# A change to a kernel

A Trainium2 kernel in Tile. Each change is traced through the code before it is run; then its result is given, and at the end why.

## The inputs

From the reference program:

~~~python
D_MODEL = 1024
BATCH = 1
SEQ = 256
DEPTH = 2
HEAD_DIM = 64
ROT_DIM = HEAD_DIM // 4
ROPE_THETA = 500000.0
DIL_GROUPS = ((128, 1), (512, 4), (2048, 16))
HEADS_PER_DIL_GROUP = 2
N_HEADS_A = len(DIL_GROUPS) * HEADS_PER_DIL_GROUP
N_HEADS_B = 6
N_HEADS_M = 4
MOBA_BLOCK = 256
MOBA_TOPK = 3
MOBA_Q_CHUNK = 32
N_MEM = 256
D_FF = 4 * D_MODEL
N_BRANCH = 3
WIDTH_A = N_HEADS_A * HEAD_DIM
WIDTH_A_OUT = HEADS_PER_DIL_GROUP * HEAD_DIM
WIDTH_B = N_HEADS_B * HEAD_DIM
WIDTH_M = N_HEADS_M * HEAD_DIM
D_IN = 3 * WIDTH_A + 3 * WIDTH_B + WIDTH_M + N_BRANCH * D_MODEL
RMS_EPS = 1e-6
NEG_INF = -1e30
DEPTH_2 = 1
GRID_W = 64
CTX_LEN = 256
MLA_HEADS = 8
QK_NOPE = 128
QK_ROPE = 64
V_DIM = 128
Q_LORA = 384
KV_LORA = 256
ROPE_BASE = 10000.0
ROPE_PAIRS = QK_ROPE // 4
Q_BLOCK = 128
ATTN_SCALE = (QK_NOPE + QK_ROPE) ** -0.5
MLA_WIDTH = MLA_HEADS * V_DIM
ML_HEADS = 4
ML_INNER = 1024
ML_HEAD_DIM = ML_INNER // ML_HEADS
QKV_BLOCK = 4
QKV_NBLK = ML_INNER // QKV_BLOCK
def setup_inputs(seed=0):
    out = dict(first_inputs(seed))
    for name, value in second_inputs(seed + 1).items():
        if name != "x":
            out[name + "_2"] = value
    return out
def setup_inputs(seed=0):
    import zlib
    import numpy as np
    out = dict(_drawn_inputs(seed))
    spreads = {}
    factors = {'norm_mix': 2.823,
     'norm_mem': 8.0,
     'ctx_2': 3.395,
     'b_mod_2': 3.679,
     'norm1_2': 8.0,
     'q_norm_2': 8.0,
     'w_uq_2': 3.277,
     'kv_norm_2': 8.0,
     'conv_b_2': 8.0,
     'w_gate_2': 2.681,
     'ml_norm_2': 47.966,
     'ml_skip_2': 8.0,
     'norm2_2': 8.0,
     'final_norm_2': 7.953}
    for name, (base, spread) in spreads.items():
        noise = np.random.default_rng([zlib.crc32(name.encode()), seed]).standard_normal(out[name].shape)
        drawn = base * np.exp(spread * noise) if base else spread * noise
        out[name] = jnp.asarray(drawn.astype(out[name].dtype))
    for name, factor in factors.items():
        out[name] = (out[name] * factor).astype(out[name].dtype)
    return out
~~~

## The kernel

This version passes the check below. Parts that the changes do not touch are left out, as marked.

~~~python
from contextlib import ExitStack
import numpy as np
import concourse.bass as bass
import concourse.tile as tile
from concourse import mybir
from concourse._compat import with_exitstack
FT = mybir.dt.float32
FR = mybir.dt.float32r
AF = mybir.ActivationFunctionType
OP = mybir.AluOpType
AX = mybir.AxisListType
PSUM = bass.MemoryType.PSUM
NEG = -1e30
EPS = 1e-6
PIECE = 512
WR = 4
WH = 4
FA = 3.0
FM = 2.0
# ... lines 20 to 26 stand in the diff
HR = 40
HK = 20
KE = {2: (0, 2), 3: (2, 4)}
HQ = 20
LP = (2, 1, 2)
E1 = 3
NP = (2, 6)
NL = 3
MS = 2
LAST = (4, 2, 1, 1)
HP = 40
MR = 8
SH0 = 0.0
SH1 = (0.34, 0.34, 0.34)
SH2 = 0.34
SH3 = 0.2
NG = 1
FX = (2.0, 5.0, 1.0, 4.0)
FL = 2.0
FG = 1.0
FRO = (3.0, 4.0)
FS = (4.0, 0.4, 0.8, 3.0, 1.0)
def shape_constants():
    f = np.float32
    P = 128
    cols, parts = {}, []
    n = 0
    def add(name, a):
        nonlocal n
        a = np.asarray(a, f).reshape(P, -1)
        cols[name] = (n, n + a.shape[1])
        n += a.shape[1]
        parts.append(a)
    q = np.arange(256)[:, None]
    k = np.arange(256)[None, :]
    cau = q >= k
    dil = np.stack([cau & (q - k <= 128), cau & ((q - k) % 4 == 0), cau & ((q - k) % 16 == 0)], 1)
    inv = (1.0 / (f(500000.0) ** (np.arange(0, 16, 2, dtype=f) / f(16)))).astype(f)
    ang = np.arange(256, dtype=f)[:, None] * inv[None]
    inv2 = (f(10000.0) ** (-np.arange(16, dtype=f) / f(16))).astype(f)
    C = np.zeros((64, 256), f)
    S = np.zeros((64, 256), f)
    for h, pos in enumerate((np.repeat(np.arange(4, dtype=f), 64), np.tile(np.arange(64, dtype=f), 4))):
        a = (pos[:, None] * inv2).astype(f).T
        for half in range(2):
            r = slice(h * 32 + half * 16, h * 32 + half * 16 + 16)
            C[r] = np.cos(a)
            S[r] = np.sin(a) * (-1 if half == 0 else 1)
    i = np.arange(P)
    add("ident", np.eye(P))
    add("ones", np.ones((P, P)))
    add("iota", np.tile(np.arange(32) + 1, (P, 1)))
    add("quad", i[:, None] // 32 == np.arange(4)[None])
    add("bdm", i[:, None] // 4 == np.arange(32)[None])
    add("gsum", (i[:, None] % 32) == np.arange(16)[None])
    split = [n]
    add("C2", np.concatenate([C, C]))
    add("S2", np.concatenate([S, S]))
    add("trif", i[:, None] <= i[None])
    add("trib", i[:, None] >= i[None])
    add("mskf", np.where(i[None] <= i[:, None], 0, NEG))
    add("mskb", np.where(i[None] >= i[:, None], 0, NEG))
    split.append(n)
    add("cos", np.cos(ang).reshape(2, P, 8).transpose(1, 0, 2))
    add("sin", np.sin(ang).reshape(2, P, 8).transpose(1, 0, 2))
    add("dil0", np.where(dil[:P, :, :P], 0, NEG))
    add("dil1", np.where(dil[P:], 0, NEG))
    add("cau0", np.where(cau[:P, :P], 0, NEG))
    add("cau1", np.where(cau[P:], 0, NEG))
    return np.ascontiguousarray(np.concatenate(parts, 1)), cols, split
def feat(v):
    v = np.asarray(v, np.float32).reshape(-1)
    return v.reshape(-1, 128).T
def vec_layout():
    sizes = [("g_mix", 16), ("g_mem", 16), ("g_mlp", 16), ("g_fin", 8), ("c", 8), ("cc", 8), ("b_mod", 48),
             ("n1", 8), ("qn", 3), ("kvn", 2), ("cw", 40), ("cb", 8), ("mln", 8), ("mls", 8), ("n2", 8),
             ("fn", 8), ("bg", 16), ("wq4", 32), ("wk4", 32), ("wv4", 32), ("wrt", 128), ("wgt", 24 * 64), ("wqr", 128)]
    cols, n = {}, 0
    for k, s in sizes:
        cols[k] = (n, n + s)
# ... lines 107 to 194 left out
def fused_kernel(ctx: ExitStack, tc: tile.TileContext, I, out):
# ... lines 196 to 202 left out
    wrp = ctx.enter_context(tc.tile_pool(name="wrp", bufs=WR, reuse_waits="tile"))
# ... lines 204 to 251 left out
        t = wrp.tile([128, 2048], FT, tag="wr", name="wr")
# ... lines 253 to 360 left out
        with tc.high_priority(offset=HR):
# ... lines 362 to 368 left out
        with tc.high_priority(offset=HB):
# ... lines 370 to 396 left out
        wkm = wrp.tile([128, 2048], FT, tag="wr", name="wr").rearrange("p (k n) -> p k n", k=8)
# ... lines 398 to 675 left out
        for pre, (S, T), after in units + [(None, (None, None), None)]:
# ... lines 677 to 799 left out
    def modulated(src, rb, sc, sh, tp, emit, eng=None):
# ... lines 801 to 861 left out
        split_x(rope2(kp, tp), *kpe)
        yield None
        o = fl_tile("p6")
        yield from w_stationary(load_w(I["w_in2"][6]), xs, o)
        for k in range(2):
            split_x(o[:, k * 256:(k + 1) * 256], qh[:, 1 + k], ql[:, 1 + k], vc("qn", 1 + k))
            t = tp.tile([128, 256], FT, tag="sq", name="sq", bufs=2)
            A.square(t, o[:, k * 256:(k + 1) * 256])
            V.tensor_tensor(ss, ss, t, op=OP.add)
        yield None
        rqb = tp.tile([128, 256], FT, tag="rb", name="rqb", bufs=2)
        turns = []
        def turn(src, d):
            heads_apart(rope2(src, tp)[:, None, :], d[:, None])
        for c in (2, 0, 1):
            w = load_w(I["w_uq"][c])
            os_ = []
            ob = None if c in QF else wk_tile("uq")
            for hf in range(2):
                o = ob[:, hf * 512:hf * 512 + 512] if ob is not None else fl_tile("uq")
                yield from w_stationary(w[:, :, hf * 256:(hf + 1) * 256], (qh, ql), o)
                os_.append(o)
                if c == 2 and hf == 0:
                    rq = rstd_cols(ss, 384, "q")
                elif c == 2:
                    bcast_rows(rq, rqb)
                elif turns:
                    turn(*turns.pop(0))
            for hf, o in enumerate(os_):
                b = c * 4 + hf * 2
                if c < 2:
                    V.tensor_tensor(qn[b // 2], pair(o), both(rqb), op=OP.mult)
                else:
                    qs = tp.tile([128, 2, 256], FT, tag="qs", name="qs", bufs=2)
                    V.tensor_tensor(qs, pair(o), both(rqb), op=OP.mult)
                    turns += [(qs[:, m], qp[b - 8 + m]) for m in range(2)]
            yield None
    def gate_weights(wg, tp):
        V.memset(wg, 0.0)
        w = tp.tile([128, nv - nvw], FT, tag="yh", name="wgt")
        nc.sync.dma_start(out=w, in_=I["vecs"][:, nvw:])
        t = w[:, :1536].rearrange("p (f k c) -> p f k c", f=24, k=4)
        for i, n in enumerate(("wq4", "wk4", "wv4")):
            u = t[:, i * 8:(i + 1) * 8]
            G.tensor_tensor(u, u, vc(n, 0, 32).rearrange("p (f k) -> p f k", k=4)[:, :, :, None].to_broadcast(
                [128, 8, 4, 16]), op=OP.mult)
            yield
        for i in (0, 2):
            V.tensor_reduce(wg[:, 8 * (i // 2):8 * (i // 2) + 8, 0:16], t[:, i * 8:(i + 1) * 8].rearrange(
                "p f k c -> p f c k"), axis=AX.X, op=OP.add)
            yield
        u = w[:, 1536:].rearrange("p (f i k) -> p f i k", f=8, i=4)
        V.tensor_tensor(u, u, vc("wk4", 0, 32).rearrange("p (f k) -> p f k", k=4)[:, :, None, :].to_broadcast(
            [128, 8, 4, 4]), op=OP.mult)
        V.tensor_reduce(vc("wq4", 0, 32).rearrange("p (f i) -> p f i", i=4), u, axis=AX.X, op=OP.add)
        yield
        s = t[:, 0:8, 0]
        V.tensor_reduce(s, t[:, 8:16].rearrange("p f k c -> p f c k"), axis=AX.X, op=OP.add)
        V.tensor_tensor(s, s, wg[:, 0:8, 0:16], op=OP.add)
        V.tensor_scalar(wg[:, 0:8, 0:16], s, 0.5, None, op0=OP.mult)
    def ml_features(xs, xc, kT, vex, gp, wg, tp, before=()):
        xm = tp.tile([128, 8, 260], FT, tag="xm", name="xm")
        V.memset(xm[:, :, 0:2], 0.0)
        V.memset(xm[:, :, 258:260], 0.0)
        def conv(j):
            for k in (2 * j, 2 * j + 1):
                pre = tp.tile([128, 256], FT, tag="pre", name="pre", bufs=2)
                A.activation(pre, xm[:, k, 0:256], AF.Identity, scale=vc("cw", k), bias=vc("cb", k))
                for w in range(1, 5):
                    V.scalar_tensor_tensor(pre, xm[:, k, w:w + 256], vc("cw", w * 8 + k), pre, op0=OP.mult,
                                           op1=OP.add)
                th = tp.tile([128, 256], FT, tag="cth", name="cth", bufs=2)
                A.activation(th, pre, AF.Tanh, scale=0.5)
                V.scalar_tensor_tensor(xc[:, k], th, 1.0, pre, op0=OP.add, op1=OP.mult)
        for j in range(4):
            o = fl_tile("xm")
            yield from w_stationary(load_w(I["w_in2"][j]), xs, o)
            A.copy(xm[:, 2 * j:2 * j + 2, 2:258], pair(o))
            if CV[j] is not None:
                conv(CV[j])
# ... lines 942 to 948 stand in the diff
            return b
        def per_token(o, n, src, f):
            for j in range(2):
                b = diagonal(n, f, j)
                for t in range(2):
                    c0 = t * 256 + j * 128
                    mm(o[:, c0:c0 + 128], src[:, f + j, t * 128:(t + 1) * 128], b, j == 0 and t == 0, True)
        def per_feature(o, n, f):
            for j in range(2):
                mm(o[:, j * 256:(j + 1) * 256], diagonal(n, f, j), xc[:, f + j], j == 0, True)
        def tokens(o):
            return o[:, 0:512].rearrange("p (t n) -> p t n", t=2)
        def products(f):
            o = acc_tile("bd")
            per_token(o, "wv4", xm[:, :, 2:258], f)
            with tc.high_priority(offset=HQ):
                V.tensor_copy(vex[:, :, f // 2], tokens(o))
            o = fl_tile("bd")
            per_feature(o, "wq4", f)
            with tc.high_priority(offset=HQ):
                A.activation(kT[:, f:f + 2], pair(o), AF.Copy, scale=1.0 / 64)
            for j in range(2):
                for i, rhs in enumerate((xc[:, f + j], xm[:, f + j, 2:258])):
                    g = 2 * j + i
                    mm(og[32 * g:32 * g + 32, 0:256], wg[:, i * 8 + f + j], rhs, f == 0, f == 6)
        drain(before)
        for f in (0, 2, 4, 6):
            products(f)
            if CV[4 + f // 2] is not None:
                conv(CV[4 + f // 2])
            yield 2.6
            yield None
        A.copy(gp[-1], og[:, 0:256])
    def gates_per_token(gp, gt):
        ps = acc_tile("gtm")
        for t in range(2):
            mm(ps[:, t * 16:(t + 1) * 16], gp[:, t * 128:(t + 1) * 128], cv("gsum"), t == 0, True)
        V.tensor_tensor(gt[:, :, 0:8], ps[:, 0:32].rearrange("p (t c) -> p t c", t=2)[:, :, 0:8],
                        vc("bg", 0, 8)[:, None, :].to_broadcast([128, 2, 8]), op=OP.add)
        for t in range(2):
            V.tensor_tensor(gt[:, 1 - t, 8:16], ps[:, t * 16 + 8:t * 16 + 16], vc("bg", 8, 8), op=OP.add)
    def log_gates(gt, gc, tp):
        g4 = gt.rearrange("p t (d i h) -> p t d i h", d=2, i=2)
        fv, iv = g4[:, :, :, 1, :], g4[:, :, :, 0, :]
        lf = tp.tile([128, 2, 2, 4], FT, tag="lf", name="lf")
        mn = tp.tile([128, 2, 2, 4], FT, tag="mn", name="mn")
        A.activation(lf, fv, AF.Abs)
        A.activation(lf, lf, AF.Exp, scale=-1.0)
        A.activation(lf, lf, AF.Ln, bias=1.0)
        V.tensor_scalar(mn, fv, 0.0, None, op0=OP.min)
        V.tensor_tensor(lf, mn, lf, op=OP.subtract)
        yield 0.3
        yield None
        ps = acc_tile("cum")
        cum = ps[:, 0:16].rearrange("p (t d h) -> p t d h", t=2, d=2)
        mm(cum[:, :, 0], cv("trif"), lf[:, :, 0], True, True)
        mm(cum[:, :, 1], cv("trib"), lf[:, :, 1], False, True)
        mm(ps[:, 16:32], ones, lf.rearrange("p t d h -> p (t d h)"), False, True)
        V.tensor_copy(gc[:, 1:3], ps[:, 0:32].rearrange("p (x t c) -> p x t c", x=2, t=2))
        V.tensor_tensor(gc[:, 0].rearrange("p t (d h) -> p t d h", d=2), iv,
                        gc[:, 1].rearrange("p t (d h) -> p t d h", d=2), op=OP.subtract)
        yield 0.5
    def rows(gc, t):
        ar = wk_tile("arow")
        for j in range(8):
            p = (t, 1 - t)[j // 4]
            across(ar[:, j * 128:(j + 1) * 128], gc[:, 0, p, j:j + 1], j % 4 == 0)
        return ar.rearrange("p (j s) -> p j s", j=8)
    def context_rows(gc, ca):
        ps = wk_tile("amax")
        PE.transpose(ps[0:16, 0:128], gc[:, 0].rearrange("p t j -> p (t j)"), ident)
        am = sm.tile([16, 1], FT, tag="amax", name="amax", bufs=1)
        V.tensor_reduce(am, ps[0:16, 0:128], axis=AX.X, op=OP.max)
        yield 0.2
        yield None
        mm(ps[:, 512:528], am.to_broadcast([16, 128]), ident[0:16, 0:16], True, True)
        V.tensor_copy(gc[:, 3], ps[:, 512:528].rearrange("p (t j) -> p t j", t=2))
        for t in range(2):
            ar = rows(gc, t)
            first, second = slice(4 * t, 4 * t + 4), slice(4 - 4 * t, 8 - 4 * t)
# ... lines 1029 to 1204 left out
                    V.tensor_scalar(p[:, i], p[:, i], den[:, i:i + 1], None, op0=OP.mult)
                return p
            def T(p):
                if t == 0:
                    PT[j] = tp.tile([128, 2, 4, 256], FT, tag="PTl", name="PTl", bufs=PTL)
                w = wk_tile("ptl")
                for i in range(2):
                    for kt in range(4):
                        c0 = (i * 4 + kt) * 128
                        PE.transpose(w[:, c0:c0 + 128], p[:, i, kt * 128:(kt + 1) * 128], ident)
                A.copy(PT[j][:, :, :, ts_], w.rearrange("p (i k n) -> p i k n", i=2, k=4))
            return S, T
        def pv(j):
            F.need(gens[j])
            o = acc_tile("pvl")
            for i in range(2):
                for kt in range(4):
                    mm(o[:, i * 256:(i + 1) * 256], vt[kt // 2][j][:, kt % 2, i * 128:(i + 1) * 128], PT[j][:, i, kt],
                       i == 0 and kt == 0, kt == 3)
            u, sl = tg[j], slice(2 * j, 2 * j + 2)
            V.scalar_tensor_tensor(u, u, 1.0, pair(o), op0=OP.add, op1=OP.mult)
            V.scalar_tensor_tensor(u, m2[:, :, j * 256:(j + 1) * 256], 0.5, u, op0=OP.mult, op1=OP.add)
            split_x(u, ys[0][:, sl], ys[1][:, sl], 0.5)
        pend, post = None, None
        for n in range(9):
            S, T = unit(n // 2, n % 2) if n < 8 else (None, None)
            p = S() if S else None
            F.fill(FM)
            if post is not None:
                pv(post)
                post = None
            if pend:
                pend[0](pend[1])
                if n % 2 == 0:
                    post = n // 2 - 1
            pend = (T, p)
        F.fill(1e9)
        yield
        pv(post)
    x2p = pool(ctx, "x2p")
    b2 = ctx.enter_context(ExitStack())
    bp = pool(b2, "bp")
    kn, vt, qn, qp = [[], []], [[], []], [], []
    for j in range(4):
        kn[0].append(bp.tile([128, 2, 256], FT, name=f"kn0{j}"))
        vt[0].append(bp.tile([128, 2, 256], FT, name=f"vt0{j}"))
    kpe = [[bp.tile([128, 256], FR, name="kpe0" + n) for n in "hl"]]
    ch = x2p.tile([128, 8, 256], FR, tag="xc", name="ch")
    cl = x2p.tile([128, 8, 256], FR, tag="hm", name="cl")
    with tc.tile_pool(name="mp1", bufs=1, reuse_waits="tile") as mp:
        src = mp.tile([128, 8, 256], FT, name="ctxT")
        nc.sync.dma_start(out=src, in_=I["ctxT"])
        def context():
            yield
            ssum = mp.tile([128, 256], FT, name="ssc")
            square_sum(src, 8, ssum, mp)
            yield
            yield
            rcc = rstd_cols(ssum, 1024, "in", fl_tile)
            yield
            rbc = mp.tile([128, 256], FT, name="rbc")
            bcast_rows(rcc, rbc, fl_tile)
            yield from modulated(src, rbc, sc1[:, 1], modT[:, 1, 0:8], mp, into(ch, cl))
        def side():
            rg = mod_rows(8, 24, (0,), mp)
            for _ in context():
                yield
                next(rg, None)
                next(rg, None)
                yield
            yield from rg
        sg = side()
        dn = mlp(1, mp, (sg, 2), dn)
        drain(sg)
        V.tensor_tensor(modT[:, 0, 16:48], macc[:, 0, 16:48], vc("b_mod", 16, 32), op=OP.add)
        V.scalar_tensor_tensor(sc1[:, 2], modT[:, 0, 32:40], 1.0, vc("n2", 0, 8), op0=OP.add, op1=OP.mult)
    b1.close()
    hh = x2p.tile([128, 8, 256], FR, tag="hh", name="hh")
    hl = x2p.tile([128, 8, 256], FR, tag="hl", name="hl")
    xs = (hh, hl)
# ... lines 1285 to 1290 stand in the diff
    gp = [mx_.tile([128, 256], FT, tag="gp", name="gp0")]
    gt = [mx_.tile([128, 2, 16], FT, name=f"gt{s}") for s in range(2)]
    yst = ctx.enter_context(ExitStack())
    yp = pool(yst, "yp", "right")
    wg = yp.tile([128, 16, 32], FT, tag="yl", name="wg")
    with ExitStack() as es:
        fp = pool(es, "b2c")
        xcc = fp.tile([128, 8, 256], FT, name="xcc")
        def ctx_path():
            yield from in_turn(ml_features((ch, cl), xcc, kTc, vex[0], gp, wg, fp, gw),
                               keys_values(0, (ch, cl), kn[0], vt[0], kpe[0], fp))
        share[0] = SH1[0]
        gw = gate_weights(wg, yp)
        cg = F.add(ctx_path())
        s1 = fp.tile([128, 256], FT, name="s1")
        s2 = fp.tile([128, 256], FT, name="s2")
        for k in updated(dn):
            for s_, sc, eng in ((s1, 1.0, G), (s2, vc("g_fin", k), V)):
                d = s_ if k == 0 else fp.tile([128, 256], FT, tag="sqf", name="sq", bufs=3)
                A.activation(d, xT[:, k], AF.Square, scale=sc)
                if k:
                    eng.tensor_tensor(s_, s_, d, op=OP.add)
            F.fill(FX[2])
        share[0] = SH1[1]
        scg = fp.tile([128, 8], FT, name="scg")
        V.tensor_tensor(scg, sc1[:, 0], vc("g_fin", 0, 8), op=OP.mult)
        F.fill(FX[0])
        r1 = rstd_cols(s1, 1024, "fin")
        ps = acc_tile("ps_s2")
        for t in range(2):
            mm(ps[:, t:t + 1], s2[:, t * 128:(t + 1) * 128], ones[:, 0:1], t == 0, True)
        r2 = fp.tile([128, 2], FT, name="r2")
        V.scalar_tensor_tensor(r2, ps[:, 0:2], 1.0 / 1024, r1, op0=OP.mult, op1=OP.mult)
        V.tensor_tensor(r2, r2, r1, op=OP.mult)
        V.tensor_scalar(r2, r2, EPS, None, op0=OP.add)
        G.tensor_tensor(r2, r2, mhalf[:, 0:2], op=OP.pow)
        V.tensor_tensor(r2, r2, r1, op=OP.mult)
        F.fill(FX[1])
        rb2 = fp.tile([128, 256], FT, name="rb2")
        bcast_rows(r2, rb2)
        rb1 = fp.tile([128, 256], FT, name="rb1")
        bcast_rows(r1, rb1)
        for _ in modulated(xT, rb2, scg, modT[:, 0, 0:8], fp, into(hh, hl)):
            F.fill(FX[3])
            next(gw, None)
            next(gw, None)
        share[0] = SH1[2]
        F.need(cg)
        sh2 = modT[:, 0, 24:32]
        ss = per.tile([128, 8], FT, name="ssh")
        lb0 = per.tile([128, 16], FT, name="lb0")
        lb_ps = fl_tile("lb0")
        sw = fp.tile([128, 8, 16], FT, name="sw")
        V.tensor_tensor(sw, vc("wrt", 0, 128).rearrange("p (k e) -> p k e", k=8),
                        sh2[:, :, None].to_broadcast([128, 8, 16]), op=OP.mult)
        sws = fp.tile([128, 16], FT, name="sws")
        V.tensor_reduce(sws, sw.rearrange("p k e -> p e k"), axis=AX.X, op=OP.add)
        mm(lb_ps[:, 0:16], ones, sws, True, True)
        V.tensor_copy(lb0, lb_ps[:, 0:16])
        for k in range(8):
            A.activation(xT[:, k], xT[:, k], AF.Copy, scale=vc("g_fin", k))
            G.tensor_tensor(xT[:, k], xT[:, k], rb1, op=OP.mult)
    xc = x2p.tile([128, 8, 256], FT, tag="xc", name="xc")
    hm = x2p.tile([128, 2, 1024], FT, tag="hm", name="hm")
    tzg = [yp.tile([128, 8, 256], FT, tag=n, name="t" + n) for n in ("yh", "yl")]
    with ExitStack() as es:
        qp_ = pool(es, "b2q")
        kT = qp_.tile([128, 8, 256], FT, name="kT")
        ca = qp_.tile([128, 8, 256], FT, name="ca")
        share[0] = SH2
        gates = [tanh_pair(7 + 8 * i + j, xs, tzg[i][:, 2 * j:2 * j + 2]) for j in range(4) for i in range(2)]
        with ExitStack() as e2:
            mlf = ml_features(xs, xc, kT, vex[1], gp, wg, pool(e2, "b2f"))
            def context_gates():
                gates_per_token(gp[0], gt[0])
                gp.append(mx_.tile([128, 256], FT, tag="gp", name="gp1"))
                yield from log_gates(gt[0], gc[0], mx_)
                for _ in range(NL):
                    yield None
                yield from context_rows(gc[0], ca)
# ... lines 1371 to 1376 left out
        lg = log_gates(gt[1], gc[1], mx_)
# ... lines 1378 to 1393 left out
        tp = pool(es, "b2k")
# ... lines 1395 to 1400 left out
    slots = ([("yp.yh",), ("yp.yl",)] + [(f"ew1.e{i}",) for i in range(E1)] +
             [("ew2.h0", "ew2.h4"), ("ew2.h1", "ew2.h5"), ("ew2.h6",), ("ew2.h2", "ew2.h8"), ("cst.cbuf2", "ew2.h9"),
              ("ew2.h3", "ew2.h10"), ("xsr.0",), ("ew2.h11", "xsr.1"), ("x2p.xc",), ("x2p.hm",)] + [("wrp.wr",)] * WR +
             [("whl.whi",), ("whl.wlo",), ("once.hl",), ("once.xT",)])
    again = [s for s in slots if not any(p.startswith(("xsr", "once")) for p in s)]
    held = {}
# ... lines 1407 to 1542 left out
    above = rt.tile([16, 1], FT, name="above")
# ... lines 1544 to 1547 left out
    V.tensor_tensor_scan(wkv, one, eq, above, op0=OP.mult, op1=OP.add)
    V.tensor_tensor(eq, wkv, eq, op=OP.mult)
    V.tensor_tensor(pre, gt, eq, op=OP.add)
    ps = acc_tile("slot")
    for t in range(2):
        PE.transpose(ps[:, t * 16:(t + 1) * 16], pre[:, t * 128:(t + 1) * 128], ident[0:16, 0:16])
    slot = ps[:, 0:32].rearrange("p (t e) -> p t e", t=2)
# ... lines 1555 to 1715 left out
~~~

## The check

Each version is built for the chip and then run in the instruction-level simulator with its race detector on. The run must end, and the outputs must be finite and agree with the reference within bounds. A version can fail by a data race, a semaphore race, a deadlock, NaN or inf, wrong values, a read of memory that it has not written, or a refusal by the build. The simulator fills memory that was never written with NaN and refuses most reads of bytes that still belong to an earlier tile. Tile gives a tile its slot at its first write; tiles of one tag take their slots in the order in which the code first writes them, while other ready work may be reordered; a deadlock over slots is found when the kernel is built. The race detector takes semaphore waits and drains, with what follows from them, as order. Queue order serves between TensorE's matmuls and transposes, except in the row-tile case below; on another engine it does not order a compute instruction's write after an earlier compute instruction's read, whatever the distance. It also counts as data races, when nothing orders them, two engines on one PSUM bank and 32-partition quadrant, reads included; two matmuls from different row tiles of one tiling mode into one bank and quadrant; and two Pool instructions in which different Q7 cores both read or both write the same 16 partitions, the cores being counted from each operand's start partition. A wait on an engine's compute instruction covers its earlier compute instructions. Most reads of SBUF or PSUM bytes last written under another tensor's name are refused, padding included.

## Change 1, to the kernel above

~~~diff
--- before.py
+++ after.py
@@ -20,7 +20,6 @@
 PTB = 1
 PTL = 1
 CV = (None, None, 0, 1, 2, 3, None, None)
-BD = 4
 QF = (2, 1)
 AB = 0
 HB = 20
@@ -942,7 +941,9 @@
             yield None
         og = acc_tile("gt")
         def diagonal(n, f, j):
-            b = tp.tile([128, 128], FT, tag="bd", name="bd", bufs=BD)
+            if (n, f + j) in blocks:
+                return blocks[n, f + j]
+            b = blocks[n, f + j] = mx_.tile([128, 128], FT, name="bd")
             G.tensor_tensor(b.rearrange("p (n k) -> p n k", k=4),
                             vc(n, (f + j) * 4, 4)[:, None, :].to_broadcast([128, 32, 4]),
                             cv("bdm")[:, :, None].to_broadcast([128, 32, 4]), op=OP.mult)
@@ -1285,6 +1286,7 @@
     mlx = ctx.enter_context(ExitStack())
     mlx2 = ctx.enter_context(ExitStack())
     mx_ = pool(mlx2, "mlx")
+    blocks = {}
     kTc = mx_.tile([128, 8, 256], FT, name="kTc")
     vex = [mx_.tile([128, 2, 4, 256], FT, name=f"vex{s}") for s in range(2)]
     gc = [mx_.tile([128, 4, 2, 8], FT, name=f"gc{s}") for s in range(2)]
~~~

### Trace

1. The hunks.
   - Hunk 1 drops the constant `BD = 4`.
   - Hunk 2 makes `diagonal(n, f, j)` return `blocks[n, f + j]` when the key exists. Otherwise it allocates `mx_.tile([128, 128], FT, name="bd")`, in place of `tp.tile(..., tag="bd", name="bd", bufs=BD)`.
   - Hunk 3 creates the empty dict `blocks` after `mx_ = pool(mlx2, "mlx")`. The only printed use of `BD` was the removed line.

2. Keys, counted by hand. `products(f)` runs for f = 0, 2, 4, 6. Each trip calls `per_token(o, "wv4", ...)` and `per_feature(o, "wq4", f)`, each with j = 0, 1. f = 0 makes (wv4,0), (wv4,1), (wq4,0), (wq4,1). f = 2 makes indices 2 and 3 for both names. f = 6 ends with (wq4,7). That is 16 tiles of 128 × 4 = 512 bytes per partition, with no repeated key inside one pass.

3. Does the second pass hit the dict? `ml_features` is called with `(ch, cl), xcc, ..., fp, gw` and later with `xs, xc, ..., pool(e2, "b2f")`. `blocks` is the same object in both, so the second pass allocates nothing. All its `mm` calls that take a diagonal read tiles written in the first pass.

4. Could the cached values be stale? `gate_weights` rewrites `wq4` through `V.tensor_reduce(vc("wq4", 0, 32)..., u, ...)`. The first pass runs `drain(before)`, with `before` = `gw`, ahead of `for f in (0, 2, 4, 6)`. So that rewrite is issued before the first `diagonal`, and Tile tracks the read after the write. `wv4` is only read in the printed lines, so the values would be right for both passes.

5. Operands. `G.tensor_tensor` writes SBUF from SBUF vectors and constants, with the same shapes as before. The Trainium skill forbids GpSimd only PSUM here, and none is touched. Each block is fully written under its own tile before its first matmul.

6. How many slots do the 16 tiles have? The call gives no `tag` and no `bufs`, and its name is the constant `"bd"`. By Tile's default, an allocation repeated at one place shares one tag, so all 16 tiles share it whether the tag comes from the name or from the variable. The surrounding code separates its tiles by distinct names: `name=f"gt{s}"`, `name=f"vex{s}"`, `name=f"kn0{j}"`. The body of `pool` is left out. The call `pool(mlx2, "mlx")` passes no count, and tiles needing two buffers elsewhere say `bufs=2`, which points to a default of one.

7. First trips with one slot. (wv4,0) takes the slot at its `G.tensor_tensor`. Its matmuls for t = 0, 1 run. Then (wv4,1) wants the slot at its first write. A tile is released only after all its accessors, and (wv4,0) has later ones: the `mm(o[:, c0:c0 + 128], ...)` of the second pass at f = 0.

8. Can that second pass run first? It is preceded by the rest of the first. `F.need(cg)` completes `ctx_path` before the main `ml_features` is traced. On TensorE, the second-pass matmuls stand after the first-pass matmul that reads (wv4,1). That matmul needs the write of (wv4,1), which needs the slot held by (wv4,0). The cycle closes: write of (wv4,1) → release of (wv4,0) → second-pass matmul → first-pass matmul on (wv4,1) → write of (wv4,1).

9. A middle and the last trip. With two or four slots, the third or fifth new block meets the same wait, since all 16 blocks are read again in the second pass. Only 16 slots would avoid it, reached on the last block (wq4,7). Under the old code each block was read only by the matmuls just after its creation, so four rotating slots freed themselves.

10. Space. One shared slot adds 512 bytes to `mx_` and removes 2 KiB from each pass's pool, so no overflow is suggested. The full total cannot be formed from the printed lines.

11. Forecast. Values and operand rules hold, and no unordered access appears, because Tile would insert the slot wait. That wait can never be met: 16 long-lived tiles share one tag with far fewer slots. The slot deadlock should be found at build, before any simulation. The remaining doubt is the unseen `pool` default.

Verdict before the run: it deadlocks (chance of passing: 8 in 100).

### Result

The version deadlocked.

~~~text
DeadlockException: Deadlock detected!
Tile bd_9513 (needed by I-9514, InstTensorTensor from kernel.py::947) is waiting for a slot of tag 'bd' (without tag= or offset=, a tile's tag is its name) of pool 'mlx' (bufs=1); all of that tag's slots are held by bd_9509.
Tile wr_9986 (needed by I-9987, InstDMACopy from kernel.py::254) is waiting for a slot of tag 'wr' (without tag= or offset=, a tile's tag is its name) of pool 'wrp' (bufs=4); all of that tag's slots are held by wr_9708, wr_9782, wr_9842, wr_9908.
If the tiles on a line above must be live at the same time, raise bufs= for their tag or give some of them another tag.
  line 1714, in kernel: with tile.TileContext(nc) as tc:
~~~

## Trying a fix

Steps 6 to 9 found this: bd_9513, needed by I-9514 at line 947, waits for the one slot of tag 'bd' in pool 'mlx', held by bd_9509 until the second pass. The wr_9986 line is likely its consequence. Each cached block needs its own tag.

~~~diff
--- before.py
+++ after.py
@@ -944,5 +944,5 @@
             if (n, f + j) in blocks:
                 return blocks[n, f + j]
-            b = blocks[n, f + j] = mx_.tile([128, 128], FT, name="bd")
+            b = blocks[n, f + j] = mx_.tile([128, 128], FT, name=f"bd{n}_{f + j}")
             G.tensor_tensor(b.rearrange("p (n k) -> p n k", k=4),
                             vc(n, (f + j) * 4, 4)[:, None, :].to_broadcast([128, 32, 4]),
~~~

Sixteen keys now give sixteen tags, so no block waits for another's release, and the second pass still reuses all of them. The weight loads should then move again. The cost is 8 KiB per partition in mlx against 2 KiB removed from each feature pool: 6 KiB more in those passes, and 8 KiB wherever mlx stays open without them. The full total is not printed, so an SBUF overflow is the main risk. Chance of passing: 66 in 100.

The patched version passed the check.

The pass confirms that sixteen tags, one per key, remove the slot deadlock and that the `mlx` pool still fits in the simulated build; the patched version was not run on a chip. The patch cures the fault and keeps the reuse across both passes. It takes 8 KiB per partition while `mlx` is open, less the 2 KiB that a feature pool no longer needs while that pool is open. That the `wr` line was a consequence was marked as likely, and it went away with the first.

## Why change 1 failed

The rule that decides the case comes from the message: without `tag=` or `offset=`, a tile's tag is its name, so one constant name in a pool with `bufs=1` gives one slot to all sixteen blocks. The removed `tag="bd", ... bufs=BD` was safe because each block was read only by the matmuls just after its creation and a second call made its own.

On a chip. The build stops while the instructions are being ordered, so no program exists and nothing reaches a chip.

The trace in hindsight. The forecast was right, by the right cause. Steps 6 to 8 decided it: one shared tag, blocks that live until the second pass, and a wait that closes on itself.

Step 6 guessed a default of one slot, because the body of `pool` is left out; the message settles it. Its general sentence, that an allocation repeated at one place shares one tag, is too wide: it holds here because the name is constant, and the patched call at the same place makes sixteen tags. Step 8 rested on code order on TensorE; the printed lines do not show all that holds the second pass back, and the stop confirms only that it could not overtake. The patched version's pass bears out step 4 on the cached values. No second fault showed.

To carry over. When tiles made by one repeated call are cached for later reuse, count how many stay live together against the slots of their tag, which without `tag=` or `offset=` is the name. Then ask whether the last reader of a tile lies behind the first write of the tile that needs its slot.
